# A change to a kernel

A Trainium2 kernel in Tile. Each change is traced through the code before it is run; then its result is given, and at the end why.

## The inputs

From the reference program:

~~~python
D_MODEL = 1024
BATCH = 1
SEQ = 256
DEPTH = 2
GRID_W = 64
CTX_LEN = 256
A_WIDTH = 512
A_GROUPS = 4
A_GROUP_DIM = A_WIDTH // A_GROUPS
A_CHUNK = 128
B_HEADS = 4
B_HEAD_DIM = 64
B_QK = B_HEADS * 2 * B_HEAD_DIM
B_V = B_HEADS * 2 * B_HEAD_DIM
Q_BLOCK = 128
ROPE_BASE = 10000.0
C_HEADS = 4
C_HEAD_DIM = 128
C_WIDTH = C_HEADS * C_HEAD_DIM
C_CONV = 3
GDN_CHUNK = 64
N_BRANCHES = 3
D_FF = 2816
FFN_CONV = 3
EPS = 1e-6
IN_SPLITS = (A_WIDTH, A_WIDTH, B_QK, B_QK, B_V, C_WIDTH, C_WIDTH, C_WIDTH, C_WIDTH,
             2 * C_HEADS, 2 * C_HEADS, N_BRANCHES * D_MODEL)
D_IN = sum(IN_SPLITS)
kernel_name = 'hybrid_gated_branch_diffusion_block'
~~~

The reference program's inputs, by name, type and shape:

~~~text
x: float32 [1, 256, 1024]
c: float32 [1, 1024]
ctx: float32 [1, 256, 1024]
c_ctx: float32 [1024]
w_mod: float32 [2, 1024, 6144]
b_mod: float32 [2, 6144]
norm1_g: float32 [2, 1024]
w_in: float32 [2, 1024, 7696]
sgu_norm_g: float32 [2, 4, 128]
sgu_w: float32 [2, 4, 128, 128]
sgu_b: float32 [2, 4, 128]
w_a_br: float32 [2, 512, 1024]
q_norm_g: float32 [2, 64]
k_norm_g: float32 [2, 64]
lambda_q1: float32 [2, 64]
lambda_k1: float32 [2, 64]
lambda_q2: float32 [2, 64]
lambda_k2: float32 [2, 64]
subln_g: float32 [2, 128]
w_b_br: float32 [2, 512, 1024]
conv_qkv_w: float32 [2, 3, 1536]
a_log: float32 [2, 2, 4]
dt_bias: float32 [2, 2, 4]
gdn_norm_g: float32 [2, 128]
w_c_br: float32 [2, 512, 1024]
w_o: float32 [2, 1024, 1024]
norm2_g: float32 [2, 1024]
w_up: float32 [2, 1024, 5632]
conv_ffn_w: float32 [2, 3, 5632]
w_down: float32 [2, 2816, 1024]
~~~

## The kernel

This version passes the check below. Parts that the changes do not touch are left out, as marked.

~~~python
import itertools
import math
from contextlib import ExitStack
import numpy as np
import concourse.bass as bass
import concourse.tile as tile
from concourse import mybir
F32 = mybir.dt.float32
F32R = mybir.dt.float32r
BF16 = mybir.dt.bfloat16
I32 = mybir.dt.int32
AF = mybir.ActivationFunctionType
ALU = mybir.AluOpType
AX = mybir.AxisListType
PSUM = bass.MemoryType.PSUM
L = 2
D = 1024
NT = 512
SEQ = 256
DFF = 2816
EPS = 1e-6
NEG = -30000.0
AHEAD = 300000
PO = {}
# ... lines 25 to 29 left out
NP = _o
NPP = PO["cq"][0]
CO = {}
# ... lines 33 to 37 left out
NCST = _o
NFIRST = CO["tri0"][0]
NKEEP = CO["mE"][0]
def shape_constants():
    c = np.zeros((128, NCST), np.float32)
    def put(name, a):
        s, e = CO[name]
        c[:, s:e] = np.asarray(a, np.float32).reshape(128, e - s)
# ... lines 46 to 49 left out
    same = half[:, None] == half[None, :]
# ... lines 51 to 69 left out
    put("eye4", np.tile(np.eye(32), (4, 1)))
    put("eye2", np.tile(np.eye(16), (8, 1)))
    nf = 16
# ... lines 73 to 83 left out
def host_layout(i):
# ... lines 85 to 95 left out
    def fm(a):
        l, k, m = a.shape
        return a.reshape(l, k // 128, 128, m // 128, 128).transpose(0, 3, 2, 1, 4)
# ... lines 99 to 109 left out
    o["sgub"] = f(np.broadcast_to(i["sgu_b"].reshape(L, 1, 512), (L, 128, 512)))
    pr = np.zeros((L, 128, NP), np.float32)
    def put(name, a):
        s, e = PO[name]
        pr[:, :, s:e] = a
    def cols(a):
        return a.reshape(L, -1, 128).transpose(0, 2, 1)
    def rep(a):
        return np.broadcast_to(a.reshape(L, 1, -1), (L, 128, a.reshape(L, -1).shape[1]))
# ... lines 119 to 134 left out
    o["lam"] = f(rep(np.stack([i["lambda_q1"], i["lambda_k1"], i["lambda_q2"], i["lambda_k2"]], 1)))
    o["par"] = f(pr.transpose(1, 0, 2))
    o["cst"] = shape_constants()
    return o
def steps(it, *counts):
    for n in counts:
        for _ in range(n):
            next(it, None)
        yield
def body(tc, a, out, dbg=None):
    nc = tc.nc
    es = ExitStack()
    with es:
        _Kernel(tc, a, out, es, dbg).run()
class _Kernel:
    def __init__(self, tc, a, out, es, dbg):
        self._gt = (None, None)
        self.tc, self.nc, self.a, self.out, self.dbg = tc, tc.nc, a, out, dbg or {}
        pool = lambda n, b, **k: es.enter_context(tc.tile_pool(name=n, bufs=b, **k))
        self.cp = pool("cp", 1)
        self.wp = pool("wp", 2)
        self.hp = pool("hp", 1)
        self.sp = pool("sp", 1)
        self.tp = pool("tp", 3)
        self.dp = pool("dp", 1, space=bass.MemoryType.DRAM)
        self.ps = pool("ps", 1, space=PSUM)
    def dump(self, name, ap):
        if name in self.dbg:
            self.nc.sync.dma_start(out=self.dbg[name], in_=ap)
    def slot(self, i, name, shape, dt=F32):
        return self.sp.tile(shape, dt, tag=f"S{i}", name=name)
    def tmp(self, name, shape, dt=F32, tag="t2", bufs=None):
        return self.tp.tile(shape, dt, tag=tag, name=name, **({} if bufs is None else {"bufs": bufs}))
    def small(self, name, shape, tag=None, bufs=1):
        return self.cp.tile(shape, F32, tag=tag or name, name=name, bufs=bufs)
    BANKS = {"p": 2, "g": 3, "a": 2, "b": 1}
    def bank(self, tag, name):
        return self.ps.tile([128, 512], F32, tag=tag, name=name, bufs=self.BANKS[tag])
    def C(self, name):
        s, e = CO[name]
        return self.cst0[:, s:e] if e <= NFIRST else self.cst[:, s - NFIRST:e - NFIRST]
    def P(self, l, name, j=None, n=1):
        s, e = PO[name]
        par = self.part[:, l, :] if e <= NPP else self.par[l]
        off = 0 if e <= NPP else NPP
        if j is None:
            return par[:, s - off:e - off]
        return par[:, s - off + j:s - off + j + n]
    def tt(self, out, a, b, op):
        self.nc.vector.tensor_tensor(out=out, in0=a, in1=b, op=op)
    def mul(self, out, a, b):
        self.tt(out, a, b, ALU.mult)
    def add(self, out, a, b):
        self.tt(out, a, b, ALU.add)
    def sub(self, out, a, b):
        self.tt(out, a, b, ALU.subtract)
    def ts(self, out, a, s1, s2, op0, op1):
        self.nc.vector.tensor_scalar(out=out, in0=a, scalar1=s1, scalar2=s2, op0=op0, op1=op1)
    def stt(self, out, a, s, b, op0, op1):
        self.nc.vector.scalar_tensor_tensor(out=out, in0=a, scalar=s, in1=b, op0=op0, op1=op1)
    def act(self, out, a, f, scale=1.0, bias=0.0, **k):
        self.nc.scalar.activation(out, a, f, bias=bias, scale=scale, **k)
    def mm(self, out, lhsT, rhs, start=True, stop=True, **k):
        self.nc.tensor.matmul(out, lhsT, rhs, start=start, stop=stop, **k)
    def rsqrt(self, out, src, scale, bias, chain):
        nc = self.nc
        shape = list(out.shape)
        v, t = (self.cp.tile(shape, F32, tag="rsq" + n + chain, name="rsq" + n, bufs=1) for n in "vt")
        if bias is None:
            v = src
        elif isinstance(bias, float):
            self.ts(v, src, scale, bias, ALU.mult, ALU.add)
        else:
            self.stt(v, src, scale, bias, ALU.mult, ALU.add)
        self.ts(out.bitcast(I32), v.bitcast(I32), -0.5, float(0x5F3759DF), ALU.mult, ALU.add)
        self.mul(t, out, out)
        self.mul(t, t, v)
        self.stt(t, t, -10 / 3, t, ALU.add, ALU.mult)
        self.stt(out, t, 5.0, out, ALU.add, ALU.mult)
        self.mul(t, out, out)
        self.stt(t, t, -0.5 * 0.375 ** 3, v, ALU.mult, ALU.mult)
        self.stt(out, t, 1.5 * 0.375, out, ALU.add, ALU.mult)
    def split(self, hi, lo, src):
        self.act(hi, src, AF.Copy)
        self.sub(lo, src, hi.bitcast(F32))
    def wload(self, src, n):
        r = self.wp.tile([128, n], F32, tag="wr", name="wr", bufs=3)
        self.nc.sync.dma_start(out=r, in_=src)
        return r
    def wblock(self, src, n, step):
        hi, lo = [], []
        r = self.wload(src, n)
        for s in range(0, n, step):
            m = min(step, n - s)
            h = self.wp.tile([128, m], F32R, tag="wh", name="wh", bufs=4)
            o = self.wp.tile([128, m], F32R, tag="wl", name="wl", bufs=4)
            self.split(h, o, r[:, s:s + m])
            hi.append(h)
            lo.append(o)
        return hi, lo
    def mm3(self, ps, wh, wl, xh, xl, first, last):
        self.mm(ps, wh, xh, start=first, stop=False)
        self.mm(ps, wl, xh, start=False, stop=False)
        self.mm(ps, wh, xl, start=False, stop=last)
    def proj_fm(self, src, kt, xh, xl, c0, ps):
        wh, wl = self.wblock(src, kt * 128, 512)
        for k in range(kt):
            i, s = k // 4, slice(k % 4 * 128, k % 4 * 128 + 128)
            self.mm3(ps[:, :NT - c0], wh[i][:, s], wl[i][:, s], xh[:, k, c0:], xl[:, k, c0:], k == 0, k == kt - 1)
    def first_load(self, srcs, i, j):
        r = self.wp.tile([128, 2, 512], F32, tag="wr", name="wr2", bufs=3)
        for n in range(2):
            self.nc.sync.dma_start(out=r[:, n], in_=srcs[j + n][:, 4 * i:4 * i + 4].rearrange("p k m -> p (k m)"))
        self.ahead[i, j] = r
    def first_w(self, srcs, i, js):
        w = []
        for j in js:
            if j % 2 == 0:
                if (i, j) not in self.ahead:
                    self.first_load(srcs, i, j)
                r = self.ahead.pop((i, j))
            h, o = (self.wp.tile([128, 512], F32R, tag=t, name=t, bufs=4) for t in ("wh", "wl"))
            self.split(h, o, r[:, j % 2])
            w.append((h, o))
        return w
    def proj_first(self, srcs, xh, xl, c0, pss):
        n = NT - c0
        for i in range(2):
            for j0 in range(0, len(srcs), 4):
                js = range(j0, min(j0 + 4, len(srcs)))
                if i == 0 and j0 == 0:
                    next(self.rest, None)
                w = self.first_w(srcs, i, js)
                parts = ([0, 1], [2, 3]) if i == 0 and j0 == 0 else ([0, 1, 2, 3],)
                for ks in parts:
                    if i + j0 + ks[0] > 0:
                        next(self.rest, None)
                    order = [(k, j) for k in ks for j in js]
                    if i == 1:
                        order.sort(key=lambda t: t[1])
                    for k, j in order:
                        s = slice(128 * k, 128 * k + 128)
                        kk = 4 * i + k
                        wh, wl = w[j - j0]
                        self.mm3(pss[j][:, :n], wh[:, s], wl[:, s], xh[:, kk, c0:], xl[:, kk, c0:], kk == 0, kk == 7)
    def run(self):
        nc = self.nc
        self.ahead, self.late, self.alt = {}, [], 0
        xf, N = self.start()
        xsrc = self.a["xT"]
        for l in range(L):
            last = l == L - 1
            if l > 0:
                self.load_par(l)
            hh, hl = self.norm_end(N, iter(()) if last else self.first)
            c0 = 256 if last else 0
            if not last:
# ... lines 292 to 294 left out
            N = self.ffn(l, hh, hl, xf, c0)
            if not last:
                xsrc = self.dp.tile([128, 8, NT], F32, tag="xs", name="xs")
# ... lines 298 to 301 left out
    def load_par(self, l, eng=None):
        self.par[l] = self.cp.tile([128, NP - NPP], F32, tag="par", name="par")
        (eng or self.nc.scalar).dma_start(out=self.par[l], in_=self.a["par"][:, l, NPP:])
    def start(self):
        nc = self.nc
        cT = self.cp.tile([128, 8, 2], F32, tag="cT", name="cT")
        nc.sync.dma_start(out=cT, in_=self.a["cT"])
        self.cst0 = self.cp.tile([128, NFIRST], F32, tag="cst0", name="cst0")
        nc.sync.dma_start(out=self.cst0, in_=self.a["cst"][:, :NFIRST])
        self.part = self.cp.tile([128, L, NPP], F32, tag="part", name="part")
        nc.sync.dma_start(out=self.part, in_=self.a["par"][:, :, :NPP])
        xf = self.load_x(self.a["xT"], nc.sync, 2)
        self.par = {}
        self.sc = self.cp.tile([128, 8, 32], F32, tag="scond", name="scond")
# ... lines 316 to 319 left out
        self.wm = {}
# ... lines 321 to 327 left out
        mods = self.mod_first(order)
        self.first = steps(mods, 0, 1)
        mods = steps(mods, 1, 2, 2, 2)
        N = self.norm_begin(0, 0, xf, 0, mods=mods)
# ... lines 332 to 334 left out
    def load_rest(self):
        nc = self.nc
        self.load_par(0, nc.sync)
        self.cst = self.cp.tile([128, NKEEP - NFIRST], F32, tag="cst", name="cst")
        nc.sync.dma_start(out=self.cst, in_=self.a["cst"][:, NFIRST:NKEEP])
        mk = self.tmp("mk", [128, 256])
        nc.sync.dma_start(out=mk, in_=self.a["cst"][:, NKEEP:])
        self.identb = self.cp.tile([128, 128], BF16, tag="identb", name="identb")
        nc.vector.tensor_copy(self.identb, self.C("ident"))
        self.maskb = self.cp.tile([128, 2, 128], BF16, tag="maskb", name="maskb")
        nc.vector.tensor_copy(self.maskb.rearrange("p a b -> p (a b)"), mk)
    def load_x(self, src, eng=None, step=4):
        t = [self.slot(4 + j, f"xf{j}", [128, 4, NT]) for j in range(2)]
        for j in range(2):
            for i in range(0, 4, step):
                (eng or self.nc.scalar).dma_start(out=t[j][:, i:i + step], in_=src[:, 4 * j + i:4 * j + i + step])
        return _Two(t)
    def lam(self, l):
# ... lines 353 to 355 left out
        v = lt.rearrange("p (a b d) -> p a b d", a=2, b=2)
        pr = self.tmp("lamp", [128, 2, 64])
        s = self.small("lams", [128, 2])
        self.mul(pr, v[:, :, 0], v[:, :, 1])
        nc.vector.tensor_reduce(out=s, in_=pr, axis=AX.X, op=ALU.add)
        self.act(s, s, AF.Exp)
        li = 0.8 - 0.6 * math.exp(-0.3 * l)
        t = self.nlam[l] = self.small("nlam", [128, 1])
        self.sub(t, s[:, 1:2], s[:, 0:1])
        nc.vector.tensor_scalar_add(t, t, -li)
    def mod_ahead(self, which, places):
        for (g, h), i in zip(which, places):
            self.wm[g, h] = r = self.slot(i, "wm", [128, 8, 256])
            self.nc.sync.dma_start(out=r, in_=self.a["wmod"][g, h])
    def mod_product(self, pm, r):
        for k in range(8):
            q = k % 4
            self.mm(pm[32 * q:32 * q + 32, :], self.sc[:, k, :], r[:, k], start=k < 4, stop=k >= 4)
    def mod_finish(self, l, pm, j, n):
        m4 = self.tmp("m4", [128, 128 * n])
        self.nc.vector.transpose(m4, pm)
        mv = m4.rearrange("p (j b r) -> p b j r", b=4, r=32)
        pc = self.bank("b", "pmc")
        for b in range(4):
            self.mm(pc[32 * b:32 * b + 32, 0:2 * n], self.C("eye4"), mv[:, b, :, 0:2], tile_position=(0, 32 * b))
        self.add(self.modv[l][:, j:j + n, :], pc[:, 0:2 * n].rearrange("p (j v) -> p j v", v=2),
                 self.P(l, "bmod", j, n).unsqueeze(2).to_broadcast([128, n, 2]))
    def mod(self):
        nc = self.nc
        sb = self.cp.tile([128, 2, 1024], F32, tag="scb", name="scb")
        nc.sync.dma_start(out=sb, in_=self.a["cB"])
        self.act(sb, sb, AF.Silu)
        for n in range(80):
            l, j = (0, 16 + n) if n < 32 else (1, n - 32)
            vs = (0, 1) if l == 0 or j < 16 else (1,)
            w = self.wp.tile([128, 1024], F32, tag="wm", name="wmt", bufs=1)
            nc.sync.dma_start(out=w, in_=self.a["wmt"][n])
            if n % 4 == 0:
                m4 = self.small("m4", [128, 4, 2], bufs=2)
            for v in vs:
                o = w if v else self.tmp("mj", [128, 1024], BF16)
                nc.vector.scalar_tensor_tensor(out=o, in0=w, scalar=1.0, in1=sb[:, v], op0=ALU.mult, op1=ALU.mult,
                                               accum_out=m4[:, n % 4, v:v + 1])
            if n % 4 == 3:
# ... lines 400 to 402 left out
    def more(self, n=1):
        for _ in range(n):
            next(self.mods, None)
    def mod_first(self, order):
        for g, h in order:
            pm = self.bank("g", "pmod")
            self.mod_product(pm[:, :256], self.wm.pop((g, h)))
            self.mod_finish(0, pm[:, :256], 4 * g + 2 * h, 2)
            yield
    def norm_begin(self, l, n, xf, c0, slots=(), mods=None):
        N = dict(l=l, n=n, xf=xf, c0=c0, mods=mods, s=24 * n)
        N["xn"] = _Two([self.slot(i, "xn", [128, 4, NT]) for i in slots]) if slots else xf
        N["a1"] = self.small(f"a1_{l}{n}", [128, 8, 2])
        N["hh"] = self.hp.tile([128, 8, NT], F32R, tag="hh", name="hh")
        N["hl"] = self.hp.tile([128, 8, NT], F32R, tag="hl", name="hl")
        N["sum"] = self.tmp("sqs", [128, NT - c0], tag="go", bufs=4)
        if mods is None:
            self.norm_gain(N, 0, 8, c0 // 256)
        return N
    def norm_gain(self, N, k0, k1, v=0):
        g = self.P(N["l"], "n2g" if N["n"] else "n1g", k0, k1 - k0).unsqueeze(2).to_broadcast([128, k1 - k0, 2 - v])
        self.stt(N["a1"][:, k0:k1, v:], self.modv[N["l"]][:, N["s"] + 8 + k0:N["s"] + 8 + k1, v:], 1.0, g, ALU.add,
                 ALU.mult)
    @staticmethod
    def halves(c0):
        return [(v, slice(256 * v, 256 * v + 256)) for v in range(c0 // 256, 2)]
    def norm_add(self, N, k):
        x, c0 = N["xf"], N["c0"]
        if k == 0:
            self.act(N["sum"], x[:, k, c0:], AF.Square)
        else:
            sq = self.tmp("sq", [128, NT - c0])
            self.act(sq, x[:, k, c0:], AF.Square)
            self.add(N["sum"], N["sum"], sq)
        if N["mods"] is None:
            for v, cs in self.halves(c0):
                self.nc.vector.tensor_scalar_mul(N["xn"][:, k, cs], x[:, k, cs], N["a1"][:, k, v:v + 1])
    def norm_end(self, N, fill=iter(())):
        c0, mods, hh, hl, xn, a1, s = (N[i] for i in ("c0", "mods", "hh", "hl", "xn", "a1", "s"))
        mv = self.modv[N["l"]]
        nt = (NT - c0) // 128
        halves = self.halves(c0)
        next(fill, None)
        pss = self.bank("b", "pss")
        for t in range(nt):
            self.mm(pss[:, t:t + 1], N["sum"][:, t * 128:t * 128 + 128], self.C("ones")[:, 0:1])
        rs = self.small("rs", [128, 4], bufs=2)
        self.rsqrt(rs[:, :nt], pss[:, :nt], 1.0 / D, EPS, "n")
        next(fill, None)
        pb = self.bank("a", "pb")
        for t in range(nt):
            self.mm(pb[:, 128 * t:128 * t + 128], rs[:, t:t + 1].to_broadcast([128, 128]), self.C("ident"))
        for k in range(8):
            if mods is None:
                self.mul(xn[:, k, c0:], xn[:, k, c0:], pb[:, :NT - c0])
                for v, cs in halves:
                    sh = mv[:, s + k, v:v + 1]
                    self.act(hh[:, k, cs], xn[:, k, cs], AF.Identity, bias=sh)
                    self.stt(hl[:, k, cs], xn[:, k, cs], sh, hh[:, k, cs].bitcast(F32), ALU.add, ALU.subtract)
        def rest():
            for k0 in range(0, 8, 2):
                if k0 < 4:
                    for k in (k0, k0 + 1):
                        self.mul(xn[:, k, c0:], xn[:, k, c0:], pb[:, :NT - c0])
                next(mods)
                self.norm_gain(N, k0, k0 + 2)
                for k in (k0, k0 + 1):
                    for v, cs in halves:
                        sc, sh = a1[:, k, v:v + 1], mv[:, s + k, v:v + 1]
                        if k0 < 4:
                            self.act(hh[:, k, cs], xn[:, k, cs], AF.Identity, scale=sc, bias=sh)
                            self.ts(xn[:, k, cs], xn[:, k, cs], sc, sh, ALU.mult, ALU.add)
                        else:
                            self.stt(xn[:, k, cs], xn[:, k, cs], sc, pb[:, cs], ALU.mult, ALU.mult)
                            self.act(hh[:, k, cs], xn[:, k, cs], AF.Identity, bias=sh)
                            self.stt(hl[:, k, cs], xn[:, k, cs], sh, hh[:, k, cs].bitcast(F32), ALU.add, ALU.subtract)
                    if k0 < 4:
                        self.sub(hl[:, k, c0:], xn[:, k, c0:], hh[:, k, c0:].bitcast(F32))
# ... lines 481 to 484 left out
    def mixer(self, l, hh, hl, xsrc, c0):
# ... lines 486 to 489 left out
        with self.tc.high_priority(offset=AHEAD):
            self.gdn_keys(g)
        with self.tc.high_priority(offset=AHEAD):
            U = self.gdn_solve(g)
        self.attn_project()
        with self.tc.high_priority(offset=AHEAD):
            self.gdn_intra(g)
        with self.tc.high_priority(offset=AHEAD):
# ... lines 498 to 506 left out
        with self.tc.high_priority(offset=AHEAD):
# ... lines 508 to 511 left out
        N = self.norm_begin(l, 1, xf, c0, (6, 7))
        for m in range(8):
            p = self.bank("pg"[m % 2], "pwo")
            self.proj_fm(self.a["wo"][l, m], 8, _Two(yh), _Two(yl), c0, p)
            self.resid(l, 16, m, xf, p, c0, 0.5)
            self.norm_add(N, m)
        return xf, N
    def resid(self, l, s, m, xf, p, c0, scale):
        if self._gt[0] != (l, s):
            gt = self.small("gt", [128, 8, 2], bufs=2)
            self._gt = (l, s), gt
            v = c0 // 256
            self.nc.vector.tensor_scalar_mul(gt[:, :, v:], self.modv[l][:, s:s + 8, v:], scale)
        gt = self._gt[1]
        for v in range(c0 // 256, 2):
            cs = slice(256 * v, 256 * v + 256)
            ps = slice(256 * v - c0, 256 * v - c0 + 256)
            self.stt(xf[:, m, cs], p[:, ps], gt[:, m, v:v + 1], xf[:, m, cs], ALU.mult, ALU.add)
    def parts(self, y, name, s0, s1):
        h = self.slot(s0, name + "h", [128, 4, NT], F32R)
        lo = self.slot(s1, name + "l", [128, 4, NT], F32R)
        for k in range(4):
            self.split(h[:, k, self.c0:], lo[:, k, self.c0:], y[:, k, self.c0:])
        return h, lo
# ... lines 536 to 568 left out
    def sgu(self):
# ... lines 570 to 576 left out
        wb = self.tp.tile([128, 2, 4, 128], F32, tag="gS", name="sguwb", bufs=1)
# ... lines 578 to 580 left out
        def use(gr, t0, p):
            gv = self.tmp("gv", [128, 2, 2, 128])
            self.act(gv, p.rearrange("p (t g c) -> p t g c", t=2, g=2), AF.Gelu_apprx_tanh)
            sq = self.tmp("gsq", [128, 2, 2, 128])
            self.act(sq, gv, AF.Square)
            ss = self.small("gss", [128, 2, 2], bufs=2)
            nc.vector.tensor_reduce(out=ss, in_=sq, axis=AX.X, op=ALU.add)
            self.rsqrt(ss, ss, 1.0 / 128, EPS, "s")
            self.mul(gv, gv, ss.unsqueeze(3).to_broadcast([128, 2, 2, 128]))
            self.late.append(lambda: mix(gr, t0, gv))
        def mix(gr, t0, gv):
            pm = self.bank("g", "pmix")
# ... lines 593 to 596 left out
            for g in range(2):
                G = 2 * gr + g
                mx = self.tmp("mx", [128, 2, 128])
                self.stt(mx, pv[:, g], self.P(l, "sg", G), bs[:, G].unsqueeze(1).to_broadcast([128, 2, 128]),
                         ALU.mult, ALU.add)
                d = gu[:, G, t0 * 128:t0 * 128 + 256].rearrange("p (t i) -> p t i", t=2)
                self.mul(d, d, mx)
        for gr in range(2):
            self.proj_tm(6 + gr, c0, lambda t0, p, gr=gr: use(gr, t0, p))
        self.dump(f"ya{l}", gu)
        return gu
    def proj_tm(self, g, c0, use, ahead=False):
        pairs = range(c0 // 256, 2)
        pt = {i: self.bank("p", f"ptm{i}") for i in pairs}
        for kb in range(2):
            wh, wl = self.wblock(self.a["wtm"][self.l, g, kb].rearrange("p k m -> p (k m)"), 1024, 512)
            for i in pairs:
                for tt in range(2):
                    o = pt[i][:, 256 * tt:256 * tt + 256]
                    xs = slice((2 * i + tt) * 128, (2 * i + tt) * 128 + 128)
                    for kk in range(4):
# ... lines 618 to 624 left out
        with ExitStack() as es:
            if ahead:
                es.enter_context(self.tc.high_priority(offset=AHEAD))
            for i in pairs:
                use(2 * i, pt[i])
    def flush(self):
        while self.late:
            self.late.pop(0)()
    def attn_project(self):
# ... lines 634 to 647 left out
        vB = self.slot(9, "vB", [128, 4, 512])
        self.aq, self.ak, self.av = qT, kT, vB
        self.qscale = self.small("qscale", [128, 4, 8])
        def use_qk(nm, dstT, gr):
            g, ct, st = tabs[nm]
            def use(t0, p):
                p8 = self.tmp("axq", [128, 2, 4, 64], tag="ta", bufs=3)
                self.act(p8, p.rearrange("p (t h d) -> p t h d", t=2, d=64), AF.Copy)
                sq = self.tmp("asq", [128, 2, 4, 64], tag="ta", bufs=3)
                self.act(sq, p8, AF.Square)
                ss = self.small("qkss", [128, 2, 4], bufs=2)
                nc.vector.tensor_reduce(out=ss, in_=sq, axis=AX.X, op=ALU.add)
                rs = self.small("qkrs", [128, 2, 4], bufs=2)
                self.rsqrt(rs, ss, 1.0 / 64, EPS, "q")
# ... lines 662 to 664 left out
                else:
                    xs = sq
                    self.mul(xc, p8, ct.unsqueeze(2).to_broadcast([128, 2, 4, 64]))
                    p5 = p8.rearrange("p t h (a b f) -> p t h a b f", a=2, b=2, f=16)
                    x5 = xs.rearrange("p t h (a b f) -> p t h a b f", a=2, b=2)
                    s5 = st.rearrange("p t (a b f) -> p t a b f", a=2, b=2)
                    for t in range(2):
                        for b in range(2):
                            self.mul(x5[:, t, :, :, b, :], p5[:, t, :, :, 1 - b, :],
                                     s5[:, t, :, b, :].unsqueeze(1).to_broadcast([128, 4, 2, 16]))
                    self.add(xc, xc, xs)
                if nm == "k":
                    self.mul(xc, xc, rs.unsqueeze(3).to_broadcast([128, 2, 4, 64]))
                else:
                    nc.vector.tensor_scalar_mul(self.qscale[:, t0:t0 + 2, 4 * gr:4 * gr + 4], rs, 0.125)
                pt = self.bank("a", "pqkT")
                pv = pt.rearrange("p (h t) -> p h t", h=2)
                for h in range(2):
                    for t in range(2):
                        nc.tensor.transpose(pv[:, h, 128 * t:128 * t + 128],
                                            xc[:, t, 2 * h:2 * h + 2, :].rearrange("p m d -> p (m d)"),
                                            self.C("ident"))
                self.act(dstT[:, 2 * gr:2 * gr + 2, 128 * t0:128 * t0 + 256], pv, AF.Copy)
            return use
        def one(w):
            gr = w % 2
            if w < 2:
                self.proj_tm(w, 0, use_qk("k", kT, gr), l == 0)
            elif w < 4:
                self.proj_tm(w, 0, lambda t0, p, gr=gr: self.act(
                    vB[:, t0:t0 + 2, 256 * gr:256 * gr + 256], p.rearrange("p (t c) -> p t c", t=2), AF.Copy))
            else:
                self.proj_tm(w, c0, use_qk("q", qT, gr), l == 0)
# ... lines 698 to 700 left out
    def attn_core(self):
        nc, l, c0 = self.nc, self.l, self.c0
        yb = self.slot(2, "yb", [128, 4, NT])
        gain = self.small("subg", [128, 1], bufs=2)
        li = 0.8 - 0.6 * math.exp(-0.3 * l)
        nc.vector.tensor_scalar_mul(gain, self.P(l, "sub"), 1.0 - li)
        for t in range(c0 // 128, 4):
            nk = 256 if t < 2 else 512
            nq = nk // 128
            s0 = self.small("s0", [128, 4], bufs=2)
            ss = self.small("oss", [128, 4], bufs=2)
            on = self.tmp("on", [128, 4, 128], tag="ta", bufs=3)
            for h in range(4):
                pr = self.tp.tile([128, 2, 512], F32, tag="p4", name="pr", bufs=2)
                mx = self.small("mx2", [128, 2], bufs=3)
                sm = self.small("sm2", [128, 2], bufs=3)
                qs = self.qscale[:, t, 2 * h:2 * h + 2]
                pss = []
                for m in range(2):
                    p = self.bank("a", "psc")
                    self.mm(p[:, :nk], self.aq[64 * m:64 * m + 64, h, 128 * t:128 * t + 128],
                            self.ak[64 * m:64 * m + 64, h, 0:nk])
                    nc.vector.tensor_reduce(out=mx[:, m:m + 1], in_=p[:, :nk], axis=AX.X, op=ALU.max)
                    pss.append(p)
                self.stt(mx, mx, -1.0, qs, ALU.mult, ALU.mult)
                for m in range(2):
                    self.act(pr[:, m, :nk], pss[m][:, :nk], AF.Exp, scale=qs[:, m:m + 1], bias=mx[:, m:m + 1],
                             accum_out=sm[:, m:m + 1])
                w = self.small("w1", [128, 1], bufs=3)
                nc.vector.reciprocal(w, sm[:, 1:2])
                self.stt(w, w, sm[:, 0:1], self.nlam[l], ALU.mult, ALU.mult)
                nc.vector.tensor_copy(s0[:, h:h + 1], sm[:, 0:1])
                at = pr[:, 1, :nk]
                self.stt(at, pr[:, 1, :nk], w, pr[:, 0, :nk], ALU.mult, ALU.add)
                pT = self.bank("g", "paT")
                for j in range(nq):
                    nc.tensor.transpose(pT[:, 128 * j:128 * j + 128], at[:, 128 * j:128 * j + 128], self.C("ident"))
                aT = self.tmp("aT", [128, nk], tag="ta", bufs=3)
                self.act(aT, pT[:, :nk], AF.Copy)
                po = self.bank("g", "po")
                for j in range(nq):
                    self.mm(po[:, :128], aT[:, 128 * j:128 * j + 128],
                            self.av[:, j, 128 * h:128 * h + 128], start=j == 0, stop=j == nq - 1)
                self.act(on[:, h], po[:, :128], AF.Copy)
                self.act(aT[:, :128], on[:, h], AF.Square, accum_out=ss[:, h:h + 1])
            self.mul(s0, s0, s0)
# ... lines 747 to 750 left out
            for h in range(4):
                nc.tensor.transpose(pT[:, 128 * h:128 * h + 128], on[:, h, :], self.C("ident"))
            self.act(yb[:, :, 128 * t:128 * t + 128], pT.rearrange("p (h t) -> p h t", h=4), AF.Copy,
                     scale=gain)
        self.dump(f"yb{l}", yb)
        return yb
    @staticmethod
    def cols(ap, t):
        v = ap.rearrange("p (c t) -> p c t", t=64)
        s = 4 * (t // 2)
        return v[:, s:s + 4:3, :] if t % 2 == 0 else v[:, s + 1:s + 3, :]
    def to_tiles(self, dst, src, c0, f):
        d = dst[:, c0:].rearrange("p (s c t) -> p s c t", c=4, t=64)
        v = src.rearrange("p (s c t) -> p s c t", c=4, t=64)
        self.act(d[:, :, 0:2], v[:, :, 0:4:3], f)
        self.act(d[:, :, 2:4], v[:, :, 1:3], f)
    def conv3(self, p, l, name, j, nt, dst, c0):
        w = [self.P(l, name, i * nt + j) for i in range(3)]
        n = NT - c0
        self.act(dst, p[:, :n], AF.Copy, scale=w[1])
        d = dst.rearrange("p (s t) -> p s t", t=SEQ)
        q = p[:, :n].rearrange("p (s t) -> p s t", t=SEQ)
        self.stt(d[:, :, 1:], q[:, :, :SEQ - 1], w[0], d[:, :, 1:], ALU.mult, ALU.add)
        self.stt(d[:, :, :SEQ - 1], q[:, :, 1:], w[2], d[:, :, :SEQ - 1], ALU.mult, ALU.add)
    def gdn_conv(self, j, dst, cc, ssp, p=None):
        l = self.l
        if p is None:
            self.alt += 1
            p = self.bank(("pp", "pa")[l][self.alt % 2], "pqkv")
            self.proj_fm(self.a["wfm"][l, j], 8, self.hh, self.hl, cc, p)
            self.flush()
        t = self.tmp("cv", [128, NT - cc])
        self.conv3(p, l, "cq", j, 12, t, cc)
        d = dst[:, j % 4, :]
        self.to_tiles(d, t, cc, AF.Silu)
        if ssp is not None:
            sq = self.tmp("csq", [128, NT])
            self.act(sq[:, cc:], d[:, cc:], AF.Square)
            if self.late:
                self.late.pop(0)()
            self.late.append(lambda: sums(sq))
        def sums(sq):
            if not ssp:
                ssp.append(self.bank("b", "ssp"))
            for tt in range(cc // 128, 4):
                self.mm(ssp[0][32 * tt:32 * tt + 32, 128 * (j % 4):128 * (j % 4) + 128],
                        self.C("ones")[:, 0:1].to_broadcast([128, 32]), sq[:, 128 * tt:128 * tt + 128])
    def gdn_rsqrt(self, name, ssp, t0):
        e = self.tmp("sse", [128, 512])
        self.act(e[32 * t0:], ssp[32 * t0:], AF.Copy)
        p = self.bank("b", "psq")
        for h in range(4):
            self.mm(p[:, 4 * h:4 * h + 4 - t0], e[32 * t0:, 128 * h:128 * h + 128],
                    self.C("ident")[32 * t0:, 32 * t0:128:32])
        r, v = self.small(name, [128, 4, 4]), self.small(name + "v", [128, 4, 4])
        self.nc.vector.tensor_scalar_add(v[:, t0:], p[:, 0:16].rearrange("p (h t) -> p t h", h=4)[:, 0:4 - t0], EPS)
        self.rsqrt(r[:, t0:], v[:, t0:], 1.0, None, "g")
        return r, v
    def gdn_begin(self):
        nc, l = self.nc, self.l
        g = {}
        kT = self.slot(1, "kT", [128, 4, NT])
        ssk = []
        nf = 6 if l == 0 else 4
        pk = [self.bank("pag"[j // 2], "pqkv") for j in range(nf)]
        self.proj_first([self.a["wfm"][l, j] for j in range(nf)], self.hh, self.hl, 0, pk)
        if l == 0:
            self.load_rest()
        for j in range(4):
            self.gdn_conv(j, kT, 0, ssk, pk[j])
        self.late.append(lambda: g.update(rk=self.gdn_rsqrt("rk", ssk[0], 0)))
        g.update(kT=kT, pq=pk[4:])
        return g
    def gdn_qv(self, g):
        l, c0 = self.l, self.c0
        qT = self.slot(2, "qT", [128, 4, NT])
        vT = self.slot(10, "vT", [128, 4, NT])
        ssq = []
        for j in ((4, 5, 8, 6, 9, 7, 10, 11), (8, 4, 9, 5, 10, 6, 11, 7))[l]:
            if j < 8:
# ... lines 831 to 833 left out
            if j == 7:
                self.late.append(lambda: g.update(rq=self.gdn_rsqrt("rq", ssq[0], c0 // 128)[0]))
        g.update(qT=qT, vT=vT)
        self.dump(f"qT{l}", qT)
    def gdn_beta(self, g):
        nc, l = self.nc, self.l
        pba = self.bank("p", "pba")
        wr = self.wload(self.a["wba"][l].rearrange("p k m -> p (k m)"), 128)
        w = self.wp.tile([128, 8, 2, 16], F32R, tag="wh", name="wh", bufs=4)
# ... lines 843 to 848 left out
        ba = self.tmp("ba", [128, NT])
        self.to_tiles(ba[:32, :], pba[:32, :], 0, AF.Copy)
        pbt = self.bank("g", "pbt")
        for t in range(4):
            self.mm(pbt[:, 16 * t:16 * t + 16], ba[:32, 128 * t:128 * t + 128], self.C("eye2")[:32])
        with self.tc.high_priority(offset=AHEAD):
            g.update(self.gdn_gates(pbt, *g["rk"]))
    def gdn_keys(self, g):
        nc, l, c0 = self.nc, self.l, self.c0
        kT = g["kT"]
        ktok = self.slot(4, "ktok", [128, 4, 4, 128])
        A = self.slot(3, "A", [128, 64, 4, 8])
        inT = self.slot(6, "inT", [128, 4, 2, 4, 64])
        Ax = A.rearrange("p f t (y h) -> p t y h f", y=2)
        g.update(ktok=ktok, A=A, inT=inT)
        for t in range(4):
            X = self.tmp("Xe", [128, 2, 4, 64], tag="tg", bufs=4)
# ... lines 866 to 871 left out
            self.sub(e[:, 1], gp[:, 1], pv[:, 1])
            self.act(e, e, AF.Exp)
            pk = self.bank("g", "pgram")
            KK = pk[:, 0:256].rearrange("p (h f) -> p h f", h=4)
            for h in range(4):
# ... lines 877 to 880 left out
            if t >= c0 // 128:
                self.sub(inT[:, t], self.decay(X, "bo", 0),
                         g["G"][:, t].rearrange("p (y h) -> p y h", y=2).unsqueeze(3).to_broadcast([128, 2, 4, 64]))
                self.act(inT[:, t], inT[:, t], AF.Exp)
            p = self.bank("g", "pkv")
            for h in range(4):
                nc.tensor.transpose(p[:, 128 * h:128 * h + 128], kT[:, h, 128 * t:128 * t + 128], self.C("ident"))
            self.act(ktok[:, t], p.rearrange("p (h d) -> p h d", h=4), AF.Copy)
        self.dump(f"A{l}", A)
    def decay(self, X, sums, w):
        pe = self.bank("g", "pE")
        self.mm(pe, self.C(sums), X.rearrange("p y h f -> p (y h f)"), stop=False)
        self.mm(pe, self.identb, self.mask(w), start=False, stop=True)
        return pe.rearrange("p (y h f) -> p y h f", y=2, h=4)
    def mask(self, w):
        return self.maskb[:, w].rearrange("p (y f) -> p y f", y=2).unsqueeze(2).to_broadcast([128, 2, 4, 64])
    def gdn_intra(self, g):
# ... lines 898 to 901 left out
        for t in range(4):
            p = self.bank("g", "pkv")
            for h in range(4):
                nc.tensor.transpose(p[:, 128 * h:128 * h + 128], g["vT"][:, h, 128 * t:128 * t + 128], self.C("ident"))
            self.act(vtok[:, t], p.rearrange("p (h d) -> p h d", h=4), AF.Copy)
            if t < c0 // 128:
                continue
            pk = self.bank("g", "pgram")
            QK = pk[:, 0:256].rearrange("p (h f) -> p h f", h=4)
# ... lines 911 to 915 left out
    def gdn_gates(self, pbt, rk, vk):
# ... lines 917 to 931 left out
        self.act(e, e, AF.Exp, scale=-1.0)
# ... lines 933 to 942 left out
        pair = lambda a: a.rearrange("p t (y h) -> p t y h", y=2)
# ... lines 944 to 962 left out
        G = G4[:, 0]
        eG, tail, gts = sm("eG"), sm("tail"), self.small("g_gts", [128, 2, 4, 8])
# ... lines 965 to 984 left out
    def gdn_scan(self, g, U):
        nc, l, c0 = self.nc, self.l, self.c0
        S = self.tp.tile([128, 2, 4, 128], F32, tag="gS", name="gS", bufs=1)
        res = []
        for s in range(2):
            out_s = c0 == 0 or s == 1
            o = {}
            for step in range(4):
                y = step // 2
                P = step if y == 0 else 3 - step
# ... lines 995 to 1012 left out
    def gdn_solve(self, g):
        nc, l, A = self.nc, self.l, g["A"]
        X = self.tp.tile([128, 32, 32], F32, tag="t4a", name="sX", bufs=1)
# ... lines 1016 to 1020 left out
        Lm = self.tp.tile([128, 32, 32], F32, tag="t4b", name="sL", bufs=1)
        T = self.tp.tile([128, 1024], F32, tag="t4c", name="sT", bufs=1)
# ... lines 1023 to 1031 left out
        LC = self.tp.tile([128, 32, 32], F32, tag="t4a", name="sLC", bufs=1)
        nc.vector.transpose(LC.rearrange("p i t -> p (i t)"), Lf)
        Lt = self.tp.tile([128, 32, 32], F32, tag="t4c", name="sLt", bufs=1)
        self.act(Lt, Lm.rearrange("p i c -> p c i"), AF.Copy)
        LR = self.tp.tile([128, 32, 32], F32, tag="t4b", name="sLR", bufs=1)
        nc.vector.transpose(LR.rearrange("p i t -> p (i t)"), Lt.rearrange("p c i -> p (c i)"))
        Z = self.tp.tile([128, 32, 32], F32, tag="t4c", name="sZ", bufs=1)
        Af = A.rearrange("p f t y -> p f (t y)")
        for hb in range(2):
# ... lines 1041 to 1047 left out
            for a in range(2):
                r = slice(64 * a, 64 * a + 32)
                self.act(Z[r, 16 * hb:16 * hb + 16].rearrange("p a b -> p (a b)"), pz[r, :], AF.Copy, scale=-1.0)
        U = self.slot(3, "U", [128, 4, 2, 4, 64])
        LCv = LC.rearrange("p i (t y h) -> p t y h i", t=4, y=2)
        LRv = LR.rearrange("p i (t y h) -> p t y h i", t=4, y=2)
        for a in range(2):
            for y in range(2):
                src = LCv if a == y else LRv
                for b in range(2):
                    r = slice(64 * a + 32 * b, 64 * a + 32 * b + 32)
                    self.act(U[r, :, y, :, 32 * b:32 * b + 32], src[r, :, y], AF.Copy)
                b = 1 if a == y else 0
                r = slice(64 * a + 32 * b, 64 * a + 32 * b + 32)
                nc.gpsimd.memset(U[r, :, y, :, 32 - 32 * b:64 - 32 * b], 0.0)
        for hb in range(2):
# ... lines 1064 to 1076 left out
            for a in range(2):
                for y in range(2):
                    b = 0 if a == y else 1
                    r = slice(64 * a + 32 * b, 64 * a + 32 * b + 32)
                    self.act(U[r, 2 * hb:2 * hb + 2, y, :, 32 - 32 * b:64 - 32 * b], pv[r, :, y], AF.Copy)
        for t in range(4):
            Ut = U[:, t].rearrange("p y h i -> p (y h) i")
            self.mul(Ut, Ut, g["r1"][:, t].unsqueeze(2).to_broadcast([128, 8, 64]))
        return U
    def gdn_step(self, q, U, S, t, y, first, out_s, o, P):
        nc = self.nc
        qT, ktok, vtok, inT = (q[n] for n in ("qT", "ktok", "vtok", "inT"))
        hs = slice(4 * y, 4 * y + 4)
        R = [slice(0, 64), slice(64, 128)]
        dirs = [0 if a == y else 1 for a in range(2)]
        b128 = lambda n: q[n][:, t, hs].unsqueeze(2).to_broadcast([128, 4, 128])
        rhs = vtok[:, t]
        if not first:
            pk = self.bank("g", "pkS")
            for h in range(4):
                for a in range(2):
                    self.mm(pk[R[a], 128 * h:128 * h + 128], q["kT"][:, h, 128 * t + 64 * a:128 * t + 64 * a + 64], S[:, dirs[a], h, :])
            rhs = self.tmp("rhs", [128, 4, 128], tag="tg", bufs=4)
            for h in range(4):
                self.stt(rhs[:, h], pk[:, 128 * h:128 * h + 128], q["neG"][:, t, 4 * y + h:4 * y + h + 1], vtok[:, t, h],
                         ALU.mult, ALU.add)
        V = self.bank("g", "pV")
        for h in range(4):
# ... lines 1105 to 1107 left out
        vn = self.tp.tile([128, 2, 4, 128], F32, tag="t4" + "abc"[(2 * t + y) % 3], name="vn", bufs=1)
        self.mul(vn[:, 1], V4, b128("tail"))
        if out_s:
            self.mul(vn[:, 0], V4, b128("r2"))
            if not first:
                pq = self.bank("g", "pq")
                for h in range(4):
                    for a in range(2):
                        ch = t * 128 + 64 * a
                        self.mm(pq[R[a], 128 * h:128 * h + 128], qT[:, h, ch:ch + 64], S[:, dirs[a], h, :])
            po = self.bank("g", "pgo")
            for h in range(4):
                for a in range(2):
                    self.mm(po[R[a], 128 * h:128 * h + 128], inT[R[a], t, y, h, :], vn[R[a], 0, h, :])
            po4 = po.rearrange("p (h e) -> p h e", h=4)
            if P not in o:
                o[P] = self.tp.tile([128, 4, 128], F32, tag="go", name="go", bufs=4)
                if first:
                    nc.vector.tensor_copy(o[P], po4)
                else:
                    self.mul(o[P], pq.rearrange("p (h e) -> p h e", h=4), b128("eG"))
                    self.add(o[P], po4, o[P])
            else:
                tq = self.tmp("tq", [128, 4, 128], tag="tg", bufs=4)
                self.mul(tq, pq.rearrange("p (h e) -> p h e", h=4), b128("eG"))
                self.add(o[P], po4, o[P])
                self.add(o[P], o[P], tq)
        for a in range(2):
            d = dirs[a]
            pS = self.bank("g", "pS")
            for h in range(4):
                self.mm(pS[:, 128 * h:128 * h + 128], ktok[R[a], t, h, :], vn[R[a], 1, h, :])
            if first:
                self.act(S[:, d].rearrange("p h e -> p (h e)"), pS, AF.Copy)
            else:
                for h in range(4):
                    self.stt(S[:, d, h], S[:, d, h], q["gts"][:, a, t, 4 * y + h:4 * y + h + 1],
                             pS[:, 128 * h:128 * h + 128], ALU.mult, ALU.add)
    def gdn_z(self):
        l, c0 = self.l, self.c0
        z = self.slot(3, "z", [128, 4, NT])
        for m in range(4):
            p = self.bank("p", "pj")
            self.proj_fm(self.a["wfm"][l, 12 + m], 8, self.hh, self.hl, c0, p)
            self.more(l == 0)
            self.flush()
            self.act(z[:, m, c0:], p[:, :NT - c0], AF.Silu)
        return z
    def gdn_out(self, outs, z):
        nc, l = self.nc, self.l
        for t, ot in outs:
            p = self.bank("b", "pgT")
            for h in range(4):
                nc.tensor.transpose(p[:, 128 * h:128 * h + 128], ot[:, h, :], self.C("ident"))
            pv = p.rearrange("p (h a t) -> p h a t", h=4, a=2)
            for h in range(4):
                zc = self.cols(z[:, h, :], t)
                self.stt(zc, pv[:, h], self.P(l, "gn"), zc, ALU.mult, ALU.mult)
        self.dump(f"yc{l}", z)
        return z
    def ffn(self, l, hh, hl, xf, c0):
        nc = self.nc
        n = NT - c0
        for hf in range(2):
            fh, fl = [], []
            for jj in range(11):
                j = hf * 11 + jj
                cv = []
                if j == 0:
                    ms = (0, 22, 1, 23)
                    first = {m: self.bank("pg"[m >= 22], "pup") for m in ms}
                    self.proj_first([self.a["wup"][l, m] for m in ms], hh, hl, c0,
                                    [first[m] for m in ms])
                for m in (j, 22 + j):
                    if m in first:
                        p = first[m]
                    else:
                        p = self.bank("pg"[m >= 22], "pup")
                        self.proj_fm(self.a["wup"][l, m], 8, hh, hl, c0, p)
                    t = self.tmp("fcv", [128, n], tag="ta", bufs=3)
                    self.conv3(p, l, "cf", m, 44, t, c0)
                    cv.append(t)
                if l == 0:
                    self.more()
                self.act(cv[0], cv[0], AF.Silu)
                self.mul(cv[0], cv[0], cv[1])
                if jj % 4 == 0:
                    fh.append(self.slot((1, 6, 7)[jj // 4], "fh", [128, 4, NT], F32R))
                    fl.append(self.slot((8, 2, 3)[jj // 4], "fl", [128, 4, NT], F32R))
                self.split(fh[-1][:, jj % 4, :n], fl[-1][:, jj % 4, :n], cv[0])
            if hf == 1 and l + 1 < L:
                N = self.norm_begin(l + 1, 0, xf, 0, (9, 10))
            for m in range(8):
                if l == 0:
                    self.more(1 + hf)
                p = self.bank("pg"[m % 2], "pdn")
                for k0, kn in ((0, 8), (8, 3)):
                    wh, wl = self.wblock(self.a["wdn"][l, hf, m][:, k0:k0 + kn].rearrange("p k m -> p (k m)"),
# ... lines 1206 to 1216 left out
    def __init__(self, tiles):
        self.t = tiles
    def __getitem__(self, key):
        p, k, c = key
        return self.t[k // 4][p, k % 4, c]
def kernel(**inputs):
# ... lines 1223 to 1227 left out
    for n, v in lay.items():
        arrays[f"in_{n}_dram"] = v
        aps[n] = nc.dram_tensor(f"in_{n}_dram", v.shape, mybir.dt.from_np(v.dtype), kind="ExternalInput").ap()
    out = nc.dram_tensor("out_0_dram", (128, 8, SEQ), F32, kind="ExternalOutput").ap()
# ... lines 1232 to 1237 left out
~~~

## The check

Each version is built for the chip and then run in the instruction-level simulator with its race detector on. The run must end, and the outputs must be finite and agree with the reference within bounds. A version can fail by a data race, a semaphore race, a deadlock, NaN or inf, wrong values, a read of memory that it has not written, or a refusal by the build. The simulator fills memory that was never written with NaN and refuses most reads of bytes that still belong to an earlier tile. Tile gives a tile its slot at its first write; tiles of one tag take their slots in the order in which the code first writes them, while other ready work may be reordered; a deadlock over slots is found when the kernel is built.

## Change 1, to the kernel above

~~~diff
--- before.py
+++ after.py
@@ -167,9 +167,11 @@
         return self.tp.tile(shape, dt, tag=tag, name=name, **({} if bufs is None else {"bufs": bufs}))
     def small(self, name, shape, tag=None, bufs=1):
         return self.cp.tile(shape, F32, tag=tag or name, name=name, bufs=bufs)
-    BANKS = {"p": 2, "g": 3, "a": 2, "b": 1}
+    BANKS = {"p": 2, "g": 3, "b": 1}
     def bank(self, tag, name):
         return self.ps.tile([128, 512], F32, tag=tag, name=name, bufs=self.BANKS[tag])
+    def pair(self, name):
+        return self.ps.tile([128, 2, 512], F32, tag="a", name=name, bufs=1)
     def C(self, name):
         s, e = CO[name]
         return self.cst0[:, s:e] if e <= NFIRST else self.cst[:, s - NFIRST:e - NFIRST]
@@ -375,7 +377,7 @@
         m4 = self.tmp("m4", [128, 128 * n])
         self.nc.vector.transpose(m4, pm)
         mv = m4.rearrange("p (j b r) -> p b j r", b=4, r=32)
-        pc = self.bank("b", "pmc")
+        pc = self.bank("g", "pmc")
         for b in range(4):
             self.mm(pc[32 * b:32 * b + 32, 0:2 * n], self.C("eye4"), mv[:, b, :, 0:2], tile_position=(0, 32 * b))
         self.add(self.modv[l][:, j:j + n, :], pc[:, 0:2 * n].rearrange("p (j v) -> p j v", v=2),
@@ -449,7 +451,7 @@
         rs = self.small("rs", [128, 4], bufs=2)
         self.rsqrt(rs[:, :nt], pss[:, :nt], 1.0 / D, EPS, "n")
         next(fill, None)
-        pb = self.bank("a", "pb")
+        pb = self.bank("b", "pb")
         for t in range(nt):
             self.mm(pb[:, 128 * t:128 * t + 128], rs[:, t:t + 1].to_broadcast([128, 128]), self.C("ident"))
         for k in range(8):
@@ -677,7 +679,7 @@
                     self.mul(xc, xc, rs.unsqueeze(3).to_broadcast([128, 2, 4, 64]))
                 else:
                     nc.vector.tensor_scalar_mul(self.qscale[:, t0:t0 + 2, 4 * gr:4 * gr + 4], rs, 0.125)
-                pt = self.bank("a", "pqkT")
+                pt = self.bank("b", "pqkT")
                 pv = pt.rearrange("p (h t) -> p h t", h=2)
                 for h in range(2):
                     for t in range(2):
@@ -715,16 +717,14 @@
                 mx = self.small("mx2", [128, 2], bufs=3)
                 sm = self.small("sm2", [128, 2], bufs=3)
                 qs = self.qscale[:, t, 2 * h:2 * h + 2]
-                pss = []
+                pss = self.pair("psc")
                 for m in range(2):
-                    p = self.bank("a", "psc")
-                    self.mm(p[:, :nk], self.aq[64 * m:64 * m + 64, h, 128 * t:128 * t + 128],
+                    self.mm(pss[:, m, :nk], self.aq[64 * m:64 * m + 64, h, 128 * t:128 * t + 128],
                             self.ak[64 * m:64 * m + 64, h, 0:nk])
-                    nc.vector.tensor_reduce(out=mx[:, m:m + 1], in_=p[:, :nk], axis=AX.X, op=ALU.max)
-                    pss.append(p)
+                nc.vector.tensor_reduce(out=mx, in_=pss[:, :, :nk], axis=AX.X, op=ALU.max)
                 self.stt(mx, mx, -1.0, qs, ALU.mult, ALU.mult)
                 for m in range(2):
-                    self.act(pr[:, m, :nk], pss[m][:, :nk], AF.Exp, scale=qs[:, m:m + 1], bias=mx[:, m:m + 1],
+                    self.act(pr[:, m, :nk], pss[:, m, :nk], AF.Exp, scale=qs[:, m:m + 1], bias=mx[:, m:m + 1],
                              accum_out=sm[:, m:m + 1])
                 w = self.small("w1", [128, 1], bufs=3)
                 nc.vector.reciprocal(w, sm[:, 1:2])
@@ -776,7 +776,7 @@
         l = self.l
         if p is None:
             self.alt += 1
-            p = self.bank(("pp", "pa")[l][self.alt % 2], "pqkv")
+            p = self.bank(("pp", "pg")[l][self.alt % 2], "pqkv")
             self.proj_fm(self.a["wfm"][l, j], 8, self.hh, self.hl, cc, p)
             self.flush()
         t = self.tmp("cv", [128, NT - cc])
@@ -812,7 +812,9 @@
         kT = self.slot(1, "kT", [128, 4, NT])
         ssk = []
         nf = 6 if l == 0 else 4
-        pk = [self.bank("pag"[j // 2], "pqkv") for j in range(nf)]
+        pk = [self.bank("p", "pqkv") for _ in range(2)]
+        pa = self.pair("pqkv")
+        pk += [pa[:, 0], pa[:, 1]] + [self.bank("g", "pqkv") for _ in range(nf - 4)]
         self.proj_first([self.a["wfm"][l, j] for j in range(nf)], self.hh, self.hl, 0, pk)
         if l == 0:
             self.load_rest()
@@ -1132,17 +1134,18 @@
                 self.mul(tq, pq.rearrange("p (h e) -> p h e", h=4), b128("eG"))
                 self.add(o[P], po4, o[P])
                 self.add(o[P], o[P], tq)
-        for a in range(2):
-            d = dirs[a]
-            pS = self.bank("g", "pS")
-            for h in range(4):
-                self.mm(pS[:, 128 * h:128 * h + 128], ktok[R[a], t, h, :], vn[R[a], 1, h, :])
-            if first:
-                self.act(S[:, d].rearrange("p h e -> p (h e)"), pS, AF.Copy)
-            else:
-                for h in range(4):
-                    self.stt(S[:, d, h], S[:, d, h], q["gts"][:, a, t, 4 * y + h:4 * y + h + 1],
-                             pS[:, 128 * h:128 * h + 128], ALU.mult, ALU.add)
+        pSs = [self.bank("g", "pS") for _ in range(2)]
+        for h in range(4):
+            for a in range(2):
+                self.mm(pSs[a][:, 128 * h:128 * h + 128], ktok[R[a], t, h, :], vn[R[a], 1, h, :])
+        if first:
+            for a in range(2):
+                self.act(S[:, dirs[a]].rearrange("p h e -> p (h e)"), pSs[a], AF.Copy)
+            return
+        for h in range(4):
+            for a in range(2):
+                self.stt(S[:, dirs[a], h], S[:, dirs[a], h], q["gts"][:, a, t, 4 * y + h:4 * y + h + 1],
+                         pSs[a][:, 128 * h:128 * h + 128], ALU.mult, ALU.add)
     def gdn_z(self):
         l, c0 = self.l, self.c0
         z = self.slot(3, "z", [128, 4, NT])
~~~

### Trace

1. The hunks in order:
 - `BANKS` loses `"a": 2`. `pair` makes a [128, 2, 512] F32 PSUM tile in tag "a", bufs=1.
 - `mod_finish`: `pc` moves from "b" to "g".
 - `norm_end`: `pb` moves from "a" to "b".
 - `use_qk`: `pqkT` moves from "a" to "b".
 - `attn_core`: two `psc` tiles become the halves of one pair, with one reduce over [128, 2, nk] into `mx`.
 - `gdn_conv`, layer 1: the alternate tag goes from "a" to "g".
 - `gdn_begin`: `pk` becomes two "p" banks, two pair halves, and nf-4 "g" banks.
 - `gdn_step`: two `pS` banks are live at once, the matmuls interleave over `a`, and the first step returns early.

2. PSUM space. Before: p 2 + g 3 + a 2 + b 1 = 8 banks. After: p 2 + g 3 + b 1 = 6, plus one pair of 2·512·4 = 4096 bytes per partition, which is 2 banks, so 8 again. The total is exactly the 16 KiB of a partition. The single slot of "a" is one contiguous 4 KiB range, so half `[:, 0]` is one whole bank and half `[:, 1]` the next. No printed call of `bank("a", …)` remains: `pb`, `pqkT`, `psc`, `"pa"` and `"pag"` are all changed. Such a call in a left-out line would fail while tracing; none is shown, and that remains a residual doubt.

3. `pc` in "g" during `proj_first` of layer 0. Does it find a bank? `mod_finish` first runs `self.nc.vector.transpose(m4, pm)`, the last reader of `pmod`. The `pc` matmuls read `m4`, so `pmod` is already free when `pc` needs its first write. One free "g" bank therefore serves pmod, pmc, pmod, pmc in turn, and each `pmc` is released by `self.add(self.modv…)`, which waits on nothing later.

4. Trips of `proj_first` with nf = 6. First: `next(self.rest)`, then k 0,1 into pk[0..3]. Second: `next(self.rest)` before k 2,3. Third, at j0 = 4: `next(self.rest)`, and only then are pk[4] and pk[5] first written into two "g" banks. Fourth, at i = 1, j0 = 0: `next(self.rest)` with `steps(mods, 1, 2, 2, 2)` asking for two more products. Two of the three "g" banks are held, and step 3 needs one. No cycle follows, because `pc` releases come from VectorE work independent of pk[4:].

5. `pb` in "b", whose slot also carries `pss`. The last reader of `pss` is the `rsqrt` call `self.rsqrt(rs[:, :nt], pss[:, :nt], …)`: its bias is a float, so `self.ts(v, src, …)` copies it into `v`. The `pb` matmuls read `rs`, which follows that. The `next(fill, None)` between them runs `mod_first`, whose `pc` is now in "g", so nothing in "b" falls between.

6. `pb` stays alive inside `rest()` through k0 = 6. Could another "b" tile be wanted meanwhile, on which `rest` depends? The old `pmc` would have been exactly that; it is in "g" now. The next printed "b" user is `ssp` in `sums`, called from `gdn_conv` after `proj_first`. The visible `next(self.rest)` calls number five for four k0 rounds, so `pb`'s readers all precede `ssp` in the code. Lines 481-484 of `norm_end` are left out. For layer 1 `mods` is None and the plain loop finishes with `pb` at once.

7. `pqkT` in "b". Its readers end at `self.act(dstT[:, …], pv, AF.Copy)`. Could `ssp` of `gdn_qv` still be open? Parts of `mixer`, `gdn_qv` and `proj_tm` are left out. Even if open, the remaining `sums` matmuls are further writes of a tile that already has its slot; they need no new "b" slot and do not read `dstT`. `pqkT` would wait, `ssp` would be read by `self.act(e[32 * t0:], ssp[32 * t0:], AF.Copy)`, and the slot would return. `psq` then follows in order. Only delay results.

8. Score pair. For m = 0 the operands lie on partitions 0-63, for m = 1 on 64-127, so the two matmuls are different row tiles. The Trainium skill's PSUM page warns that two row tiles must not write one bank together. Here `pss[:, 0, :nk]` and `pss[:, 1, :nk]` lie in different banks, and nk ≤ 512 keeps each in its own. Each has `start=True`, which clears only the bank it writes.

9. The reduce: `in_=pss[:, :, :nk]` is [128, 2, 256] for t < 2 and [128, 2, 512] otherwise; axis X leaves [128, 2], the shape of `mx`. Is one read over two banks legal? The skill's advanced-details page says that TRN2 can read multiple PSUM banks in one instruction. Both halves are written before it for exactly the columns read. The Exp calls then read `pss[:, m, :nk]` with the same `qs` and `mx` columns, so the arithmetic is unchanged.

10. One pair slot over heads h = 0, 1, … 3. Head 1's first score matmul waits for head 0's second Exp. That Exp needs `pr` (bufs 2), `sm` and `mx` (bufs 3). `pr` of head 0 and head 1 fit together; head 2 needs `pr` of head 0, released by its transposes of `at` into `paT` in "g". Those transposes need no later pair. This closes without a cycle.

11. `gdn_begin`: `pa[:, 0]` and `pa[:, 1]` are [128, 512] views. `pss[j][:, :n]` with n = 512 slices them, and `conv3` slices with `p[:, :n]` before its rearrange, so a view works as a tile did. k == 0 opens each bank's group separately, so neither start clears the other's bits. The pair's last readers are the convs of j = 2, 3, before any `psc` in the code. In layer 1, nf - 4 = 0 adds no "g" bank and `pk[4:]` is empty, as before.

12. `gdn_conv` in layer 1 with "g": `proj_fm` writes, `flush` runs (printed `sums` and `gdn_rsqrt` use only "b"), then `conv3` reads and frees. The tile waits on nothing in "g" that follows it.

13. `gdn_step`: two `pS` in "g" out of three. Earlier holders are `pV`, freed by the two `vn` products, and `pq` and `pgo`, freed by the adds into `o[P]`. None of these reads `S` as updated afterwards. Attention's `paT` and `po` of the same layer come later in tag order. The two `pS` tiles are adjacent in first-write order, and the release of the earlier holders waits on neither of them, so two slots come free.

14. The interleaved matmuls: `ktok[R[a]]` puts a = 0 on rows 0-63 and a = 1 on rows 64-127, able to overlap in the array. They write `pSs[0]` and `pSs[1]`, separate banks, which satisfies the row-tile rule. Within one bank the four h slices are disjoint columns with no accumulation.

15. State update: d = `dirs[a]`, gts index (a, t, 4y+h) and `pSs[a]` keep their old pairing; only the loop order changed. On the first step both directions are written, since `dirs` holds 0 and 1, before `return`. Nothing followed in the old function, so nothing is skipped. The stt reads one PSUM tensor and one SBUF tensor, which VectorE allows.

16. Weighing: no fault follows from a printed line. The riskiest new access is `pb` holding the sole "b" slot across the `rest()` rounds; it is closed by `pc = self.bank("g", "pmc")`, with "g" left one bank beside pk[4:]. The residual risk is a left-out "a" user or an unseen "b" or "g" chain. The forecast is a pass.

Verdict before the run: it passes the check (chance of passing: 82 in 100).

### Result

The version passed the check. It also gave the right result on a Trainium2 chip.

## Why change 1 passed

A near version deadlocked:

~~~text
DeadlockException: Deadlock detected!
Tile pmc_207 (needed by I-208, InstMatmult from kernel.py::200) is waiting for a slot of tag 'b' of pool 'ps' (bufs=1); all of that tag's slots are held by pb_183.
Tile wh_335 (needed by I-337, InstActivation from kernel.py::198) is waiting for a slot of tag 'wh' (without tag= or offset=, a tile's tag is its name) of pool 'wp' (bufs=4); all of that tag's slots are held by wh_224, wh_228, wh_232, wh_236.
Tile m4_352 (needed by I-353, InstStreamTranspose from kernel.py::378) is waiting for a slot of tag 't2' of pool 'tp' (bufs=3); all of that tag's slots are held by m4_205, m4_275, m4_292.
[cut]
~~~

From that version to this one:

~~~diff
--- before.py
+++ after.py
@@ -378,5 +378,5 @@
         self.nc.vector.transpose(m4, pm)
         mv = m4.rearrange("p (j b r) -> p b j r", b=4, r=32)
-        pc = self.bank("b", "pmc")
+        pc = self.bank("g", "pmc")
         for b in range(4):
             self.mm(pc[32 * b:32 * b + 32, 0:2 * n], self.C("eye4"), mv[:, b, :, 0:2], tile_position=(0, 32 * b))
~~~

The easiest place to break was the move of `pb` to the one-slot tag "b" (`"b": 1`). `pb` is written in `norm_end` and read until the last round of `rest()`. For k0 ≥ 4 the read is `self.stt(xn[:, k, cs], xn[:, k, cs], sc, pb[:, cs], ALU.mult, ALU.mult)`. There `sc` is a column of `a1`, made by `norm_gain` from `modv`, and `modv` is filled by `mod_finish` out of `pc`.

The near version kept `pc = self.bank("b", "pmc")`. Its message names the pair: `pmc_207` waits for the slot of tag 'b', held by `pb_183`. `pb` is released only after all its readers, and the later ones need gains that `pmc` must produce, so the cycle closes. The `wh_335` and `m4_352` waits are likely its consequences.

`pc = self.bank("g", "pmc")` breaks it. `pmod` is last read by the transpose into `m4` before `pc` is written, and pk[4] and pk[5] leave one of three "g" banks. In the kernel before the change, `pb` sat in "a", away from `pmc` in "b". The deciding rule, that a new tile waits until its tag's slot is released, comes from the message and the stated check. The printed lines supply the dependency.

The simulator passed the version, and the separate chip run gave the right result.

The trace in hindsight. The forecast was right. Steps 3 to 6 decided it; step 6 named the old `pmc` in "b" as the tile `rest` would have depended on, and the near version confirms it.

Step 13 is incomplete: "Earlier holders are pV, … pq and pgo" leaves out `pkS`, also in "g" on non-first steps; its readers, the `rhs` products, precede `pV`'s matmuls. It also misstates two releases: `pq` is freed by the product with `b128("eG")`, not by an add, and on a first step `pgo` is freed by `nc.vector.tensor_copy(o[P], po4)`. None of these waits on a `pS` tile of the same step, so the conclusion stands. Step 12 checks `flush` for "b" users only, while a queued `mix` takes "g"; whether one is queued there depends on the left-out order in `mixer`.

Steps 6 and 7 lean on left-out lines. The passing build settles the doubts about an unseen "a" user and slot cycles. Other schedules: not run.

To carry over. When a long-lived PSUM tile is moved into a tag with one slot, list every tile of that tag first written after it and before its last reader, and check whether any of its readers needs any of their results.
